# A change to a kernel

A Trainium2 kernel in Tile. Each change is traced through the code before it is run; then its result is given, and at the end why.

## The inputs

From the reference program:

~~~python
D_MODEL = 2048
BATCH = 1
SEQ = 256
DEPTH = 1
GRID_W = 64
MEM_LEN = 256
ATT_HEAD_DIM = 128
ATT_WIDTH = D_MODEL // 2
ATT_HEADS = ATT_WIDTH // ATT_HEAD_DIM
ATT_KV_HEADS = 2
Q_BLOCK = 128
ROPE_THETA = 10000.0
ML_WIDTH = D_MODEL - ATT_WIDTH
ML_HEADS = 4
ML_V_DIM = ML_WIDTH // ML_HEADS
ML_QK_DIM = ML_V_DIM // 2
ML_CHUNK = 64
MIX_WIDTH = ATT_WIDTH + ML_WIDTH
IN_SPLITS = (ATT_WIDTH, ATT_KV_HEADS * ATT_HEAD_DIM, ATT_KV_HEADS * ATT_HEAD_DIM,
             ML_HEADS * ML_QK_DIM, ML_HEADS * ML_QK_DIM, ML_WIDTH, ML_WIDTH,
             2 * ML_HEADS, 2 * ML_HEADS)
IN_TOTAL = sum(IN_SPLITS)
XA_HEADS = 4
XA_HEAD_DIM = D_MODEL // XA_HEADS
PEER_HEADS = 8
PEER_NKEYS = 128
PEER_EXPERTS = PEER_NKEYS * PEER_NKEYS
PEER_TOPK = 16
PEER_QDIM = 256
PEER_BLOCK = 128
ALPHA = (2.0 * DEPTH) ** 0.25
BETA = (8.0 * DEPTH) ** -0.25
LN_EPS = 1e-5
RMS_EPS = 1e-6
kernel_name = "hybrid_attn_mlstm_peer_encoder"
_first_inputs = setup_inputs
~~~

The reference program's inputs, by name, type and shape:

~~~text
x: float32 [1, 256, 2048]
mem: float32 [1, 256, 2048]
w_in: float32 [1, 2048, 4624]
b_igate: float32 [1, 2, 4]
b_fgate: float32 [1, 2, 4]
att_q_norm: float32 [1, 128]
att_k_norm: float32 [1, 128]
ml_norm: float32 [1, 1024]
w_out: float32 [1, 2048, 2048]
ln1_g: float32 [1, 2048]
ln1_b: float32 [1, 2048]
xa_wq: float32 [1, 2048, 2048]
xa_wk: float32 [1, 2048, 2048]
xa_wv: float32 [1, 2048, 2048]
xa_wo: float32 [1, 2048, 2048]
ln2_g: float32 [1, 2048]
ln2_b: float32 [1, 2048]
peer_wq: float32 [1, 2048, 2048]
peer_subkeys: float32 [1, 8, 2, 128, 128]
peer_u: float32 [1, 16384, 2048]
peer_v: float32 [1, 16384, 2048]
ln3_g: float32 [1, 2048]
ln3_b: float32 [1, 2048]
~~~

## The kernel

This version passes the check below.

~~~python
import math
from collections import deque
from contextlib import ExitStack
import concourse.bass as bass
import concourse.tile as tile
from concourse import mybir
from concourse.masks import make_identity
F32 = mybir.dt.float32
F32R = mybir.dt.float32r
U32 = mybir.dt.uint32
AF = mybir.ActivationFunctionType
ALU = mybir.AluOpType
AX = mybir.AxisListType
P = 128
T = 256
NT = 2
D = 2048
KT = D // P
ALPHA = 2.0 ** 0.25
LN_EPS = 1e-5
RMS_EPS = 1e-6
NEG = -1.0e30
HEADS = 8
NQ = 32
LEAD = 12
def body(tc, x, xT, memT, w_inA, w_inB, b_igate, b_fgate, att_q_norm, att_k_norm, ml_norm, w_out,
         ln1_g, ln1_b, xa_wq, xa_wk, xa_wv, xa_wo, ln2_g, ln2_b, lncol,
         peer_wq, subkeysT, peer_uT, peer_v, ln3_g, ln3_b, cos_t, sin_t, out,
         dbg=None, nq=NQ):
    nc = tc.nc
    V, S, G, PE = nc.vector, nc.scalar, nc.gpsimd, nc.tensor
    dbg = dbg or {}
    def dump(name, ap):
        if name in dbg:
            nc.sync.dma_start(dbg[name], ap)
    ctx = ExitStack()
    def pool(name, bufs=1, space=None, stack=ctx):
        kw = {"space": space} if space is not None else {}
        return stack.enter_context(tc.tile_pool(name=name, bufs=bufs, **kw))
    PS = bass.MemoryType.PSUM
    cp = pool("const")
    opB_p = pool("opB")
    acc_p = pool("acc")
    raw_p = pool("raw", 5)
    hi_p = pool("hi", 3)
    lo_p = pool("lo", 3)
    ps_tp = pool("ps_tp", 2, PS)
    ps_ms = pool("ps_ms", 2, PS)
    ps_pj = pool("ps_pj", 4, PS)
    dram = pool("dram", 1, bass.MemoryType.DRAM)
    def tp_tile(name):
        return ps_tp.tile([P, 512], F32, name=name, tag="tp")
    def ms_tile(name):
        return ps_ms.tile([P, 512], F32, name=name, tag="ms")
    def pj_tile(name):
        return ps_pj.tile([P, 512], F32, name=name, tag="pj")
    def raw_tile(name):
        return raw_p.tile([P, 2048], F32, name=name, tag="raw")
    ident = cp.tile([P, P], F32, name="ident")
    make_identity(nc, ident)
    iota = cp.tile([P, P], F32, name="iota")
    G.iota(iota, [[1, P]], channel_multiplier=0, allow_small_or_imprecise_dtypes=True)
    eps_c = cp.tile([P, 2], F32, name="eps_c")
    G.memset(eps_c[:, 0:1], RMS_EPS)
    G.memset(eps_c[:, 1:2], LN_EPS)
    def copy_on(eng, dst, src):
        if eng == 0:
            S.copy(dst, src)
        else:
            V.tensor_copy(dst, src)
    def split(hi, lo, src):
        S.copy(hi, src)
        V.tensor_tensor(lo, src, hi.bitcast(F32), ALU.subtract)
    def rsqrt(dst, src, scale, eps_ap, tmp_pool, n, nm):
        v = tmp_pool.tile([P, n], F32, name=f"rsv_{nm}", tag=f"rsv{n}")
        t = tmp_pool.tile([P, n], F32, name=f"rst_{nm}", tag=f"rst{n}")
        V.tensor_scalar(v, src, scale, eps_ap, ALU.mult, ALU.add)
        S.activation(t, v, AF.Ln)
        S.activation(dst, t, AF.Exp, scale=-0.5)
        V.tensor_tensor(t, dst, dst, ALU.mult)
        V.tensor_tensor(t, t, v, ALU.mult)
        V.tensor_scalar(t, t, -0.5, 1.5, ALU.mult, ALU.add)
        V.tensor_tensor(dst, dst, t, ALU.mult)
    def new_op(p, nm):
        return (p.tile([P, KT, T], F32R, name=nm + "_h", tag="oph"),
                p.tile([P, KT, T], F32R, name=nm + "_l", tag="opl"))
    def op_chunk(op, src, kg, nm):
        xs = raw_tile(f"{nm}s{kg}")[:, :1024].rearrange("p (k t) -> p k t", k=4)
        nc.sync.dma_start(xs, src[kg])
        hv, lv = op[0][:, kg * 4:kg * 4 + 4, :], op[1][:, kg * 4:kg * 4 + 4, :]
        split(hv, lv, xs)
    def proj_gen(op, w, width, nm, consumer, ps_tile=None, before=None):
        ps = [(ps_tile or pj_tile)(f"{nm}_ps{t}") for t in range(NT)]
        for kg in range(4):
            if before is not None:
                before(kg)
            raw = raw_tile(f"{nm}_r{kg}").rearrange("p (k c) -> p k c", k=4)[:, :, :width]
            nc.sync.dma_start(raw, w[kg])
            for k2 in range(2):
                hi = hi_p.tile([P, 1024], F32R, name=f"{nm}_h{kg}{k2}", tag="hi")
                lo = lo_p.tile([P, 1024], F32R, name=f"{nm}_l{kg}{k2}", tag="lo")
                hv = hi.rearrange("p (k c) -> p k c", k=2)[:, :, :width]
                lv = lo.rearrange("p (k c) -> p k c", k=2)[:, :, :width]
                split(hv, lv, raw[:, 2 * k2:2 * k2 + 2, :])
                for kk in range(2):
                    k = kg * 4 + k2 * 2 + kk
                    st, sp = k == 0, k == KT - 1
                    for t in range(NT):
                        s = slice(t * P, (t + 1) * P)
                        PE.matmul(ps[t][:, :width], op[0][:, k, s], hv[:, kk, :], start=st, stop=False)
                        PE.matmul(ps[t][:, :width], op[1][:, k, s], hv[:, kk, :], start=False, stop=False)
                    for t in range(NT):
                        s = slice(t * P, (t + 1) * P)
                        PE.matmul(ps[t][:, :width], op[0][:, k, s], lv[:, kk, :], start=False, stop=sp)
            if kg == 3:
                consumer(ps)
            yield
    side = deque()
    def step(n):
        while n > 0 and side:
            if next(side[0], "end") == "end":
                side.popleft()
            else:
                n -= 1
    def proj(*a, n=0, **k):
        for _ in proj_gen(*a, **k):
            step(n)
    lnc = cp.tile([P, 4, KT], F32, name="lnc")
    nc.scalar.dma_start(lnc, lncol)
    st1 = ExitStack()
    opA_p = pool("opA", 1, None, st1)
    st2 = ExitStack()
    ap_ = pool("attn", 1, None, st2)
    ap2 = pool("attn2", 2, None, st2)
    xop = new_op(opA_p, "xT")
    csr = raw_tile("csr")
    cs = csr[:, :512].rearrange("p (a n c) -> p a n c", a=2, n=NT)
    grow = csr[:, 512:768].rearrange("p (a c) -> p a c", a=2)
    nc.scalar.dma_start(cs[:, 0], cos_t.rearrange("(n p) c -> p n c", p=P))
    nc.scalar.dma_start(cs[:, 1], sin_t.rearrange("(n p) c -> p n c", p=P))
    nc.scalar.dma_start(grow[:, 0, :], att_q_norm.to_broadcast([P, P]))
    nc.scalar.dma_start(grow[:, 1, :], att_k_norm.to_broadcast([P, P]))
    bgate = ap_.tile([P, 16], F32, name="bgate")
    nc.scalar.dma_start(bgate[:, 0:8], b_igate.rearrange("o a b -> o (a b)").to_broadcast([P, 8]))
    nc.scalar.dma_start(bgate[:, 8:16], b_fgate.rearrange("o a b -> o (a b)").to_broadcast([P, 8]))
    tabc = ap_.tile([P, 2, NT, P], F32, name="tabc")
    tabs = ap_.tile([P, 2, NT, P], F32, name="tabs")
    for w_ in range(2):
        V.tensor_tensor(tabc[:, w_], cs[:, 0], grow[:, w_].unsqueeze(1).to_broadcast([P, NT, P]), ALU.mult)
        for hf in range(2):
            dst = tabs[:, w_].rearrange("p n (g h f) -> p n g h f", g=2, h=2)
            sn = cs[:, 1].rearrange("p n (g h f) -> p n g h f", g=2, h=2)
            gr = grow[:, w_].rearrange("p (g h f) -> p g h f", g=2, h=2)
            for n in range(NT):
                V.tensor_tensor(dst[:, n, :, hf, :], sn[:, n, :, hf, :], gr[:, :, 1 - hf, :], ALU.mult)
    mixop = new_op(opB_p, "mixT")
    hA = acc_p.tile([P, NT, D], F32, name="hA", tag="acc")
    hm = hA[:, :, 0:1024]
    mk = ap_.tile([P, NT, 512], F32, name="mk")
    mva = ap_.tile([P, NT, 4, 257], F32, name="mva")
    so = ap_.tile([P, NT, 1024], F32, name="so")
    gt = ap_.tile([P, NT, 16], F32, name="gt")
    G.memset(mva[:, :, :, 256:257], 1.0)
    def to_hA(c0):
        def f(ps):
            for t in range(NT):
                copy_on(t, hA[:, t, c0:c0 + 512], ps[t])
        return f
    def softmax_rows(sp, p, nblk, scale, nm):
        mx = ap2x.tile([P, nblk], F32, name=f"mx{nm}", tag=f"mx{nblk}")
        ls = ap2x.tile([P, nblk], F32, name=f"ls{nm}", tag=f"ls{nblk}")
        V.tensor_reduce(mx, sp, AX.X, ALU.max)
        V.tensor_scalar(mx, mx, -scale, None, ALU.mult)
        for j in range(nblk):
            S.activation(p[:, j, :], sp[:, j, :], AF.Exp, bias=mx[:, j:j + 1], scale=scale,
                         accum_out=ls[:, j:j + 1])
        V.reciprocal(ls, ls)
        for j in range(nblk):
            V.tensor_scalar(p[:, j, :], p[:, j, :], ls[:, j:j + 1], None, ALU.mult)
    ap2x = ap2
    def rope():
        ss = ap_.tile([P, NT, 10], F32, name="ss")
        for tt in range(NT):
            for h in range(10):
                scr = ap2.tile([P, 256], F32, name=f"sq{tt}{h}", tag="sq")
                S.activation(scr[:, :P], hA[:, tt, h * P:(h + 1) * P], AF.Square,
                             accum_out=ss[:, tt, h:h + 1])
            yield
        rs = ap_.tile([P, NT, 10], F32, name="rs")
        rsqrt(rs.rearrange("p a b -> p (a b)"), ss.rearrange("p a b -> p (a b)"),
              1.0 / P, eps_c[:, 0:1], ap_, 20, "qk")
        for tt in range(NT):
            for h0, nh, w_ in ((8, 2, 1), (0, 4, 0), (4, 4, 0)):
                qv = hA[:, tt, h0 * P:(h0 + nh) * P].rearrange("p (h f) -> p h f", h=nh)
                V.tensor_tensor(qv, qv, rs[:, tt, h0:h0 + nh].unsqueeze(2).to_broadcast([P, nh, P]), ALU.mult)
                t1 = ap2.tile([P, 4, P], F32, name=f"rt1_{tt}{h0}", tag="rt1", bufs=1)[:, :nh]
                t2 = ap2.tile([P, 4, P], F32, name=f"rt2_{tt}{h0}", tag="rt2")[:, :nh]
                q6 = qv.rearrange("p h (g a f) -> p h g a f", g=2, a=2)
                t6 = t2.rearrange("p h (g a f) -> p h g a f", g=2, a=2)
                s6 = tabs[:, w_, tt].rearrange("p (g a f) -> p g a f", g=2, a=2)
                for g_ in range(2):
                    for hf in range(2):
                        G.tensor_tensor(t6[:, :, g_, hf, :], q6[:, :, g_, 1 - hf, :],
                                        s6[:, g_, hf, :].unsqueeze(1).to_broadcast([P, nh, 32]), ALU.mult)
                V.tensor_tensor(t1, qv, tabc[:, w_, tt].unsqueeze(1).to_broadcast([P, nh, P]), ALU.mult)
                V.tensor_tensor(qv, t1, t2, ALU.add)
                yield
    def gqa():
        kT = ap_.tile([P, 2, T], F32, name="kT")
        def heads_T(dst, h0, nm):
            tp = tp_tile(nm)
            for j in range(2):
                for tt in range(NT):
                    PE.transpose(tp[:, j * T + tt * P:j * T + (tt + 1) * P],
                                 hA[:, tt, (h0 + j) * P:(h0 + j + 1) * P], ident)
            V.tensor_copy(dst.rearrange("p a b -> p (a b)"), tp)
        heads_T(kT, 8, "kTtp")
        yield
        scale = P ** -0.5
        for hp in range(4):
            kv = hp // 2
            qT = ap2.tile([P, 2, T], F32, name=f"qT{hp}", tag="qT")
            heads_T(qT, hp * 2, f"qTtp{hp}")
            yield
            pts = []
            for tt in range(NT):
                sp = ms_tile(f"gsp{hp}{tt}")
                for j in range(2):
                    PE.matmul(sp[:, j * T:(j + 1) * T], qT[:, j, tt * P:(tt + 1) * P], kT[:, kv, :],
                              start=True, stop=True)
                p = ap2.tile([P, 2, T], F32, name=f"gp{hp}{tt}", tag=f"gp{tt}", bufs=1)
                softmax_rows(sp.rearrange("p (a b) -> p a b", a=2), p, 2, scale, f"g{hp}{tt}")
                pts.append(p)
                yield
            o = ms_tile(f"go{hp}")
            for j in range(2):
                tp = tp_tile(f"gpt{hp}{j}")
                for sc in range(2):
                    for tt in range(NT):
                        PE.transpose(tp[:, sc * T + tt * P:sc * T + (tt + 1) * P],
                                     pts[tt][:, j, sc * P:(sc + 1) * P], ident)
                pT = ap2.tile([P, 2, T], F32, name=f"gpT{hp}{j}", tag="pT")
                copy_on(j, pT.rearrange("p a b -> p (a b)"), tp)
                for sc in range(2):
                    PE.matmul(o[:, j * T:(j + 1) * T], hA[:, sc, 1280 + kv * P:1280 + (kv + 1) * P],
                              pT[:, sc, :], start=sc == 0, stop=sc == 1)
                yield
            split(mixop[0][:, hp * 2:hp * 2 + 2, :], mixop[1][:, hp * 2:hp * 2 + 2, :],
                     o.rearrange("p (a b) -> p a b", a=2))
    ml = {}
    def mgates():
        V.tensor_tensor(gt, gt, bgate.unsqueeze(1).to_broadcast([P, NT, 16]), ALU.add)
        az = ap_.tile([P, NT, 8], F32, name="az")
        zf = gt[:, :, 8:16]
        S.activation(az, zf, AF.Abs)
        S.activation(az, az, AF.Exp, scale=-1.0)
        S.activation(az, az, AF.Ln, bias=1.0)
        V.scalar_tensor_tensor(zf, zf, 0.0, az, ALU.min, ALU.subtract)
        rows = raw_tile("gate_rows")
        li, lf, b = (rows[:4, i * 512:(i + 1) * 512].rearrange("p (a b) -> p a b", a=2) for i in range(3))
        zz = rows[:4, 1536:1536 + T]
        for dst, c0 in ((li, 0), (lf, 8)):
            tp = tp_tile(f"gtp{c0}")
            for d in range(2):
                for tt in range(NT):
                    PE.transpose(tp[:4, d * T + tt * P:d * T + (tt + 1) * P],
                                 gt[:, tt, c0 + 4 * d:c0 + 4 * d + 4], ident)
            V.tensor_copy(dst.rearrange("p a b -> p (a b)"), tp[:4, :])
        nM = ap_.tile([4, 2, T], F32, name="nM")
        eg = lf
        G.memset(zz, 0.0)
        yield
        def dr(a, d):
            return a[:, d, :] if d == 0 else a[:, d, ::-1]
        for d in range(2):
            V.tensor_tensor_scan(dr(b, d), dr(lf, d), zz, 0.0, ALU.add, ALU.add)
        V.tensor_tensor(li, li, b, ALU.subtract)
        for d in range(2):
            V.tensor_tensor_scan(dr(nM, d), dr(li, d), dr(li, d), 0.0, ALU.max, ALU.max)
        V.tensor_tensor(eg, b, nM, ALU.add)
        S.activation(eg.rearrange("p a b -> p (a b)"), eg.rearrange("p a b -> p (a b)"), AF.Exp, scale=-1.0)
        V.tensor_scalar(nM, nM, -1.0, None, ALU.mult)
        yield
        col = ap_.tile([P, 2, 2, NT, 4], F32, name="gcol")
        tp = tp_tile("gcoltp")
        for q, src in ((0, li), (1, eg)):
            for d in range(2):
                for tt in range(NT):
                    o = ((q * 2 + d) * NT + tt) * 4
                    PE.transpose(tp[:, o:o + 4], src[:, d, tt * P:(tt + 1) * P], ident[:4, :4])
        V.tensor_copy(col.rearrange("p a b c d -> p (a b c d)"), tp[:, :32])
        sel = ap_.tile([4, 4, P], F32, name="sel")
        V.tensor_copy(sel, ident[:4, :4].unsqueeze(2).to_broadcast([4, 4, P]))
        msk = ap_.tile([P, 2, P], F32, name="msk")
        G.memset(msk, 0.0)
        G.affine_select(msk[:, 0, :], msk[:, 0, :], pattern=[[1, P]], compare_op=ALU.is_ge, fill=NEG,
                        base=0, channel_multiplier=-1)
        G.affine_select(msk[:, 1, :], msk[:, 1, :], pattern=[[-1, P]], compare_op=ALU.is_ge, fill=NEG,
                        base=0, channel_multiplier=1)
        ml.update(nM=nM, col=col, sel=sel, msk=msk)
        mss = ap_.tile([P, NT, 4], F32, name="mss")
        ml.update(hm=hm, mss=mss)
        yield
    def mlstm(h):
        nM, col, sel, msk, hm, mss = (ml[k] for k in ("nM", "col", "sel", "msk", "hm", "mss"))
        qkT = ap2.tile([P, 2, T], F32, name=f"mqkT{h}", tag="mqkT")
        tp = tp_tile(f"mqkp{h}")
        for tt in range(NT):
            PE.transpose(tp[:, tt * P:(tt + 1) * P], hA[:, tt, 1536 + h * P:1536 + (h + 1) * P], ident)
            PE.transpose(tp[:, T + tt * P:T + (tt + 1) * P], mk[:, tt, h * P:(h + 1) * P], ident)
        S.copy(qkT.rearrange("p a b -> p (a b)"), tp)
        sT = ms_tile(f"msT{h}")
        for st in range(2):
            PE.matmul(sT[:, st * T:(st + 1) * T], qkT[:, 1, st * P:(st + 1) * P], qkT[:, 0, :],
                      start=True, stop=True)
        sS = ap2.tile([P, 2, T], F32, name=f"msS{h}", tag="msS", bufs=1)
        S.activation(sS.rearrange("p a b -> p (a b)"), sT, AF.Copy, scale=P ** -0.5)
        yield
        W = []
        for d in range(2):
            bc = tp_tile(f"mbc{h}{d}")
            PE.matmul(bc[:, :T], sel[:, h, :], nM[:, d, :], start=True, stop=True)
            dd = ap2.tile([P, 3, P], F32, name=f"mD{h}{d}", tag="mD")
            V.tensor_tensor(dd[:, 0:2, :], bc[:, :T].rearrange("p (a b) -> p a b", a=2),
                            msk[:, d, :].unsqueeze(1).to_broadcast([P, 2, P]), ALU.add)
            for st in range(2):
                S.activation(dd[:, st, :], dd[:, st, :], AF.Exp, bias=col[:, 0, d, st, h:h + 1])
            so_, to_ = (0, 1) if d == 0 else (1, 0)
            S.activation(dd[:, 2, :], bc[:, to_ * P:(to_ + 1) * P], AF.Exp, bias=col[:, 0, d, so_, h:h + 1])
            for st in range(2):
                V.tensor_tensor(dd[:, st, :], sS[:, st, st * P:(st + 1) * P], dd[:, st, :], ALU.mult)
            V.tensor_tensor(dd[:, 2, :], sS[:, so_, to_ * P:(to_ + 1) * P], dd[:, 2, :], ALU.mult)
            W.append(dd)
            yield
        for tt in range(NT):
            ps = []
            for d in range(2):
                o = ms_tile(f"mo{h}{tt}{d}")
                off = (d == 0 and tt == 1) or (d == 1 and tt == 0)
                PE.matmul(o[:, :257], W[d][:, tt, :], mva[:, tt, h, :], start=True, stop=not off)
                if off:
                    PE.matmul(o[:, :257], W[d][:, 2, :], mva[:, 1 - tt, h, :], start=False, stop=True)
                r = ap2.tile([P, 1], F32, name=f"mr{h}{tt}{d}", tag=f"mr{d}")
                V.tensor_tensor(r, o[:, 256:257], col[:, 1, d, tt, h:h + 1], ALU.max)
                V.scalar_tensor_tensor(r, o[:, 256:257], -1.0, r, ALU.mult, ALU.max)
                V.reciprocal(r, r)
                hv = hm[:, tt, h * 256:(h + 1) * 256]
                if d == 0:
                    S.activation(hv, o[:, :256], AF.Copy, scale=r)
                else:
                    V.scalar_tensor_tensor(hv, o[:, :256], r, hv, ALU.mult, ALU.add)
            scr = ap2.tile([P, 256], F32, name=f"msq{h}{tt}", tag="sq")
            S.activation(scr, hv, AF.Square, accum_out=mss[:, tt, h:h + 1])
            yield
    def mlstm_out():
        hm, mss = ml["hm"], ml["mss"]
        rs = ap_.tile([P, NT, 4], F32, name="mrs")
        rsqrt(rs.rearrange("p a b -> p (a b)"), mss.rearrange("p a b -> p (a b)"),
              1.0 / 256, eps_c[:, 0:1], ap_, 8, "ml")
        for tt in range(NT):
            for h in range(4):
                c = slice(h * 256, (h + 1) * 256)
                V.scalar_tensor_tensor(hm[:, tt, c], hm[:, tt, c], rs[:, tt, h:h + 1], so[:, tt, c],
                                       ALU.mult, ALU.mult)
        for kp in range(4):
            tp = tp_tile(f"mltp{kp}")
            for j in range(2):
                for tt in range(NT):
                    k = kp * 2 + j
                    PE.transpose(tp[:, j * T + tt * P:j * T + (tt + 1) * P], hm[:, tt, k * P:(k + 1) * P], ident)
            sl = slice(8 + kp * 2, 10 + kp * 2)
            split(mixop[0][:, sl, :], mixop[1][:, sl, :], tp.rearrange("p (a b) -> p a b", a=2))
    mlrow = raw_tile("mlrow")
    def sig(dst, src):
        S.activation(dst, src, AF.Exp, scale=-1.0)
    def sig2(c):
        for tt in range(NT):
            V.tensor_scalar(so[:, tt, c], so[:, tt, c], 1.0, None, ALU.add)
            V.reciprocal(so[:, tt, c], so[:, tt, c])
            G.tensor_tensor(so[:, tt, c], so[:, tt, c], mlrow[:, c], ALU.mult)
    def c_mk(ps):
        for t in range(NT):
            copy_on(t, mk[:, t, :], ps[t])
    def c_mv(h0):
        def f(ps):
            for t in range(NT):
                copy_on(t, mva[:, t, h0:h0 + 2, 0:256], ps[t].rearrange("p (a b) -> p a b", a=2))
        return f
    def c_g(ps):
        for t in range(NT):
            V.tensor_copy(gt[:, t, :], ps[t][:, 248:264])
        side.append(mgates())
        for t in range(NT):
            sig(so[:, t, 776:1024], ps[t][:, 0:248])
        sig2(slice(776, 1024))
    def c_mo(c0, w):
        def f(ps):
            for t in range(NT):
                sig(so[:, t, c0:c0 + w], ps[t][:, :w])
            sig2(slice(c0, c0 + w))
        return f
    def xchunk(kg):
        op_chunk(xop, xT, kg, "x")
        if kg == 3:
            nc.scalar.dma_start(mlrow[:, :1024], ml_norm.to_broadcast([P, 1024]))
    proj(xop, w_inB[1], 264, "pg", c_g, before=xchunk)
    proj(xop, w_inA[2], 512, "p2", to_hA(1024), n=1)
    proj(xop, w_inA[0], 512, "p0", to_hA(0), n=1)
    proj(xop, w_inA[1], 512, "p1", to_hA(512), n=1)
    side.append(rope())
    side.append(gqa())
    proj(xop, w_inA[3], 512, "p3", to_hA(1536), n=2)
    proj(xop, w_inA[4], 512, "p4", c_mk, n=2)
    proj(xop, w_inA[5], 512, "p5", c_mv(0), n=2)
    side.append(mlstm(0))
    side.append(mlstm(1))
    proj(xop, w_inA[6], 512, "p6", c_mv(2), n=3)
    side.append(mlstm(2))
    side.append(mlstm(3))
    proj(xop, w_inA[7], 512, "p7", c_mo(0, 512), n=4)
    proj(xop, w_inB[0], 264, "p8", c_mo(512, 264), n=4)
    step(1000)
    mlstm_out()
    dump("att_h", mixop[0].bitcast(F32))
    dump("att_l", mixop[1].bitcast(F32))
    st2.close()
    st2 = ExitStack()
    cr_ = pool("cross", 1, None, st2)
    cr2 = pool("cross2", 2, None, st2)
    ap2x = cr2
    res = acc_p.tile([P, NT, D], F32, name="res1", tag="acc")
    for tt in range(NT):
        nc.sync.dma_start(res[:, tt, :], x[0, tt * P:(tt + 1) * P, :])
    def add_res(bn, blk):
        def f(ps):
            c = slice(blk * 512, (blk + 1) * 512)
            for t in range(NT):
                V.scalar_tensor_tensor(res[:, t, c], res[:, t, c], ALPHA, ps[t], ALU.mult, ALU.add)
                V.bn_stats(bn[:, t, blk, :], res[:, t, c])
        return f
    def ln_stats(bn, nm, pl):
        mv = pl.tile([P, NT, 2], F32, name=f"mv{nm}", tag="lnmv")
        rs = pl.tile([P, NT], F32, name=f"lrs{nm}", tag="lnrs")
        nb = pl.tile([P, NT], F32, name=f"lnb{nm}", tag="lnnb")
        for t in range(NT):
            V.bn_aggr(mv[:, t, :], bn[:, t])
        rsqrt(rs, mv[:, :, 1], 1.0, eps_c[:, 1:2], pl, NT, f"ln{nm}")
        V.scalar_tensor_tensor(nb, mv[:, :, 0], -1.0, rs, ALU.mult, ALU.mult)
        return rs, nb, mv
    def ln_to_op(op, bn, li_, nm, pl, pl2):
        rs, nb, mv = ln_stats(bn, nm, pl)
        for blk in range(4):
            c = slice(blk * 512, (blk + 1) * 512)
            S.activation(res[:, 0, c], res[:, 0, c], AF.Identity, bias=nb[:, 0:1], scale=rs[:, 0:1])
            V.tensor_scalar(res[:, 1, c], res[:, 1, c], rs[:, 1:2], nb[:, 1:2], ALU.mult, ALU.add)
            for kp in range(2):
                tp = tp_tile(f"{nm}tp{blk}{kp}")
                tm = pl2.tile([P, 2, T], F32, name=f"{nm}tm{blk}{kp}", tag="lntm")
                k0 = blk * 4 + kp * 2
                for j in range(2):
                    for tt in range(NT):
                        PE.transpose(tp[:, j * T + tt * P:j * T + (tt + 1) * P],
                                     res[:, tt, (k0 + j) * P:(k0 + j + 1) * P], ident)
                for j in range(2):
                    V.tensor_scalar(tm[:, j, :], tp[:, j * T:(j + 1) * T],
                                    lnc[:, 2 * li_, k0 + j:k0 + j + 1], lnc[:, 2 * li_ + 1, k0 + j:k0 + j + 1],
                                    ALU.mult, ALU.add)
                hv, lv = op[0][:, k0:k0 + 2, :], op[1][:, k0:k0 + 2, :]
                S.copy(hv, tm)
                V.tensor_tensor(lv, tm, hv.bitcast(F32), ALU.subtract)
    def ln_res(g_row, b_row, nm):
        gr = raw_tile(f"{nm}g")
        br = raw_tile(f"{nm}b")
        nc.sync.dma_start(gr, g_row.to_broadcast([P, D]))
        nc.sync.dma_start(br, b_row.to_broadcast([P, D]))
        for t in range(NT):
            G.tensor_tensor(res[:, t, :], res[:, t, :], gr, ALU.mult)
            G.tensor_tensor(res[:, t, :], res[:, t, :], br, ALU.add)
    bn1 = cr_.tile([P, NT, 4, 6], F32, name="bn1")
    for blk in range(4):
        proj(mixop, w_out[blk], 512, f"wo{blk}", add_res(bn1, blk))
    x1op = new_op(opB_p, "x1T")
    ln_to_op(x1op, bn1, 0, "l1", cr_, cr2)
    mop = new_op(opA_p, "memT")
    for kg in range(4):
        op_chunk(mop, memT, kg, "m")
    ckT = cr_.tile([P, KT, T], F32, name="ckT")
    cv = cr_.tile([P, NT, D], F32, name="cv")
    def block_T(dst, ps, nm):
        kb = cr2.tile([P, NT, 512], F32, name=f"kb{nm}", tag="kb")
        for t in range(NT):
            copy_on(t, kb[:, t, :], ps[t])
        for kp in range(2):
            tp = tp_tile(f"{nm}btp{kp}")
            for j in range(2):
                for tt in range(NT):
                    PE.transpose(tp[:, j * T + tt * P:j * T + (tt + 1) * P],
                                 kb[:, tt, (kp * 2 + j) * P:(kp * 2 + j + 1) * P], ident)
            copy_on(kp, dst[:, kp * 2:kp * 2 + 2, :], tp.rearrange("p (a b) -> p a b", a=2))
    for blk in range(4):
        proj(mop, xa_wk[blk], 512, f"wk{blk}",
             lambda ps, blk=blk: block_T(ckT[:, blk * 4:blk * 4 + 4, :], ps, f"k{blk}"))
    def c_v(blk):
        def f(ps):
            for t in range(NT):
                copy_on(t, cv[:, t, blk * 512:(blk + 1) * 512], ps[t])
        return f
    for blk in range(4):
        proj(mop, xa_wv[blk], 512, f"wv{blk}", c_v(blk))
    ln_res(ln1_g, ln1_b, "l1r")
    oop = new_op(opA_p, "oT")
    def cross_head(h):
        def f(ps):
            qT = cr2.tile([P, 4, T], F32, name=f"cqT{h}", tag="cqT")
            block_T(qT, ps, f"q{h}")
            sp = ms_tile(f"csp{h}")
            for tt in range(NT):
                for k in range(4):
                    PE.matmul(sp[:, tt * T:(tt + 1) * T], qT[:, k, tt * P:(tt + 1) * P], ckT[:, h * 4 + k, :],
                              start=k == 0, stop=k == 3)
            p = cr2.tile([P, 2, T], F32, name=f"cp{h}", tag="cp")
            softmax_rows(sp.rearrange("p (a b) -> p a b", a=2), p, 2, 512 ** -0.5, f"c{h}")
            tp = tp_tile(f"cpt{h}")
            for sc in range(2):
                for tt in range(NT):
                    PE.transpose(tp[:, sc * T + tt * P:sc * T + (tt + 1) * P],
                                 p[:, tt, sc * P:(sc + 1) * P], ident)
            pT = cr2.tile([P, 2, T], F32, name=f"cpT{h}", tag="cpT")
            S.copy(pT.rearrange("p a b -> p (a b)"), tp)
            for kp in range(2):
                o = ms_tile(f"co{h}{kp}")
                for j in range(2):
                    c0 = h * 512 + (kp * 2 + j) * P
                    for sc in range(2):
                        PE.matmul(o[:, j * T:(j + 1) * T], cv[:, sc, c0:c0 + P], pT[:, sc, :],
                                  start=sc == 0, stop=sc == 1)
                sl = slice(h * 4 + kp * 2, h * 4 + kp * 2 + 2)
                split(oop[0][:, sl, :], oop[1][:, sl, :], o.rearrange("p (a b) -> p a b", a=2))
        return f
    for h in range(4):
        proj(x1op, xa_wq[h], 512, f"wq{h}", cross_head(h))
    bn2 = cr_.tile([P, NT, 4, 6], F32, name="bn2")
    for blk in range(4):
        proj(oop, xa_wo[blk], 512, f"wx{blk}", add_res(bn2, blk))
    x2op = new_op(opB_p, "x2T")
    ln_to_op(x2op, bn2, 1, "l2", cr_, cr2)
    dump("x2_h", x2op[0].bitcast(F32))
    dump("x2_l", x2op[1].bitcast(F32))
    st2.close()
    st1.close()
    stU = ExitStack()
    ghp = pool("gh", min(LEAD, nq), None, stU)
    sm_ = pool("small", 1, None, stU)
    gd = dram.tile([P, 16, P, 16], F32, name="gate_dram")
    stA = ExitStack()
    ta = pool("topA", 1, None, stA)
    ta2 = pool("topA2", 2, None, stA)
    toh = pool("toh", 6, None, stA)
    skT = ta.tile([P, 16, P], F32, name="skT")
    nc.sync.dma_start(skT, subkeysT)
    slT = ta.tile([P, 3, T], F32, name="slT")
    tvs = [ta.tile([P, 16, 16], F32, name=f"tv{t}") for t in range(NT)]
    tis = [ta.tile([P, 16, 16], U32, name=f"ti{t}") for t in range(NT)]
    def top16(vals, idx, src, scratch):
        V.max(vals[:, 0:8], src)
        V.max_index(idx[:, 0:8], vals[:, 0:8], src)
        V.match_replace(scratch, vals[:, 0:8], src, -3.0e38)
        V.max(vals[:, 8:16], scratch)
        V.max_index(idx[:, 8:16], vals[:, 8:16], scratch)
    def topk1(blk, tt, sS):
        for j in range(4):
            scr = ta2.tile([P, P], F32, name=f"scr{blk}{tt}{j}", tag="scr")
            top16(tvs[tt][:, blk * 4 + j, :], tis[tt][:, blk * 4 + j, :], sS[:, j, :], scr)
            if j % 2:
                yield
    def c_pq(blk):
        def f(ps):
            qbT = raw_tile(f"pqb{blk}")
            qb = qbT[:, :1024].rearrange("p (n c) -> p n c", n=NT)
            for t in range(NT):
                copy_on(t, qb[:, t, :], ps[t])
            qT = qbT[:, 1024:].rearrange("p (k t) -> p k t", k=4)
            for kp in range(2):
                tp = tp_tile(f"pqtp{blk}{kp}")
                for j in range(2):
                    for tt in range(NT):
                        PE.transpose(tp[:, j * T + tt * P:j * T + (tt + 1) * P],
                                     qb[:, tt, (kp * 2 + j) * P:(kp * 2 + j + 1) * P], ident)
                copy_on(0, qT[:, kp * 2:kp * 2 + 2, :], tp.rearrange("p (a b) -> p a b", a=2))
            for tt in range(NT):
                sp = ms_tile(f"pss{blk}{tt}")
                for j in range(4):
                    PE.matmul(sp[:, j * P:(j + 1) * P], qT[:, j, tt * P:(tt + 1) * P], skT[:, blk * 4 + j, :],
                              start=True, stop=True)
                sS = ta2.tile([P, 4, P], F32, name=f"psS{blk}{tt}", tag="psS")
                S.copy(sS.rearrange("p a b -> p (a b)"), sp)
                side.append(topk1(blk, tt, sS))
        return f
    for blk in range(4):
        proj(x2op, peer_wq[blk], 512, f"pq{blk}", c_pq(blk), n=1)
    ln_res(ln2_g, ln2_b, "l2r")
    ghs = {}
    def Ugen(q):
        def done(h):
            g = ghp.tile([P, NT, 512], F32, name=f"gh{q}", tag="gh")
            for t in range(NT):
                S.activation(g[:, t, :], h[t], AF.Gelu)
            ghs[q] = g
        return proj_gen(x2op, peer_uT[q], 512, f"u{q}", done, ps_tile=pj_tile if q < LEAD else ms_tile)
    def topk2(tt):
        iF, jF, bS = (ta2.tile([P, HEADS, 16], F32, name=f"{n}{tt}", tag=n) for n in ("iF", "jF", "bS"))
        tf = ta2.tile([P, 16, 16], F32, name=f"tf{tt}", tag="tf")
        V.tensor_copy(tf, tis[tt])
        tvv = tvs[tt].rearrange("p (h c) a -> p h c a", c=2)
        tff = tf.rearrange("p (h c) a -> p h c a", c=2)
        for hp in range(4):
            cand = ta2.tile([P, 2, 16, 16], F32, name=f"cand{tt}{hp}", tag="cand")
            pos = ta2.tile([P, 2, 16], U32, name=f"pos{tt}{hp}", tag="pos")
            for j in range(2):
                h = hp * 2 + j
                V.tensor_tensor(cand[:, j], tvv[:, h, 0, :].unsqueeze(2).to_broadcast([P, 16, 16]),
                                tvv[:, h, 1, :].unsqueeze(1).to_broadcast([P, 16, 16]), ALU.add)
                scr = ta2.tile([P, 256], F32, name=f"scc{tt}{h}", tag="scc")
                top16(bS[:, h, :], pos[:, j, :], cand[:, j].rearrange("p a b -> p (a b)"), scr)
                yield
            ab = ta2.tile([P, 2, 2, 16], U32, name=f"ab{tt}{hp}", tag="ab")
            V.tensor_scalar(ab[:, 0], pos, 4, None, ALU.logical_shift_right)
            V.tensor_scalar(ab[:, 1], pos, 15, None, ALU.bitwise_and)
            abf = ta2.tile([P, 2, 2, 16], F32, name=f"abf{tt}{hp}", tag="abf")
            V.tensor_copy(abf, ab)
            for c, dst in ((0, iF), (1, jF)):
                eq = ta2.tile([P, 32, 16], F32, name=f"eq{tt}{hp}{c}", tag="eq")
                V.tensor_tensor(eq, abf[:, c].rearrange("p h k -> p (h k)").unsqueeze(2).to_broadcast([P, 32, 16]),
                                iota[:, :16].unsqueeze(1).to_broadcast([P, 32, 16]), ALU.is_equal)
                for j in range(2):
                    ev = eq[:, j * 16:(j + 1) * 16, :]
                    G.tensor_tensor(ev, ev, tff[:, hp * 2 + j, c, :].unsqueeze(1).to_broadcast([P, 16, 16]),
                                    ALU.mult)
                V.tensor_reduce(dst[:, hp * 2:hp * 2 + 2, :].rearrange("p h k -> p (h k)"), eq, AX.X, ALU.add)
            yield
        mxs = ta2.tile([P, HEADS], F32, name=f"mxs{tt}", tag="mxs")
        V.tensor_copy(mxs, bS[:, :, 0])
        V.tensor_tensor(bS, bS, mxs.unsqueeze(2).to_broadcast([P, HEADS, 16]), ALU.subtract)
        S.activation(bS, bS, AF.Exp)
        V.tensor_reduce(mxs, bS, AX.X, ALU.add)
        V.reciprocal(mxs, mxs)
        V.tensor_tensor(bS, bS, mxs.unsqueeze(2).to_broadcast([P, HEADS, 16]), ALU.mult)
        tp = tp_tile(f"sltp{tt}")
        for i, src in enumerate((iF, jF, bS)):
            PE.transpose(tp[:, i * P:(i + 1) * P], src.rearrange("p h k -> p (h k)"), ident)
        V.tensor_copy(slT[:, :, tt * P:(tt + 1) * P], tp[:, :3 * P].rearrange("p (a b) -> p a b", a=3))
        V.tensor_scalar(niT[:, tt * P:(tt + 1) * P], slT[:, 0, tt * P:(tt + 1) * P], -1.0, None, ALU.mult)
        yield
    niT = ta.tile([P, T], F32, name="niT")
    def gates(tt):
        for tch in range(tt * 8, tt * 8 + 8):
            stg = raw_tile(f"stg{tch}").rearrange("p (i t) -> p i t", i=P)
            for t4 in range(4):
                gp = ms_tile(f"gp{tch}_{t4}")
                for t1 in range(4):
                    t = tch * 16 + t4 * 4 + t1
                    ohj = toh.tile([P, P], F32, name=f"ohj{t}", tag="ohj")
                    ohi = toh.tile([P, P], F32, name=f"ohi{t}", tag="ohi")
                    V.tensor_scalar(ohj, iota, slT[:, 1, t:t + 1], slT[:, 2, t:t + 1], ALU.is_equal, ALU.mult)
                    if t1 % 2:
                        S.activation(ohi, iota, AF.Abs, bias=niT[:, t:t + 1])
                        S.activation(ohi, ohi, AF.Relu, bias=1.0, scale=-1.0)
                    else:
                        V.tensor_scalar(ohi, iota, slT[:, 0, t:t + 1], None, ALU.is_equal)
                    PE.matmul(gp[:, t1 * P:(t1 + 1) * P], ohj, ohi, start=True, stop=True)
                S.copy(stg[:, :, t4 * 4:(t4 + 1) * 4].rearrange("p i t -> p t i"),
                       gp.rearrange("p (t i) -> p t i", t=4))
                yield
            nc.sync.dma_start(gd[:, tch], stg)
    for tt in range(NT):
        side.append(topk2(tt))
        side.append(gates(tt))
    for q in range(min(LEAD, nq)):
        for _ in Ugen(q):
            step(2)
    step(1000)
    dump("slT", slT)
    stA.close()
    stV = ExitStack()
    gp_ = pool("gate", 2, None, stV)
    aop = pool("aop", 2, None, stV)
    atp = pool("at", 2, None, stV)
    Gt = {}
    am = {}
    def Agen(q):
        if q % 2 == 0:
            gg = gp_.tile([P, 16, 8, 16], F32, name=f"G{q}", tag="G")
            nc.sync.dma_start(gg, gd[:, :, q * 4:q * 4 + 8, :])
            Gt[0] = gg
        gg = Gt[0]
        ah = aop.tile([P, 4, T], F32R, name=f"ah{q}", tag="ah")
        al = aop.tile([P, 4, T], F32R, name=f"al{q}", tag="al")
        for b in range(2):
            tp = tp_tile(f"ta{q}_{b}")
            for a in range(2):
                for t in range(NT):
                    PE.transpose(tp[:, a * T + t * P:a * T + (t + 1) * P],
                                 ghs[q][:, t, (2 * b + a) * P:(2 * b + a + 1) * P], ident)
            at = atp.tile([P, 2, T], F32, name=f"at{q}_{b}", tag="at")
            i0 = (q % 2) * 4 + 2 * b
            for a in range(2):
                V.tensor_tensor(at[:, a, :].rearrange("p (c t) -> p c t", c=16),
                                tp[:, a * T:(a + 1) * T].rearrange("p (c t) -> p c t", c=16),
                                gg[:, :, i0 + a, :], ALU.mult)
            sl = slice(2 * b, 2 * b + 2)
            S.copy(ah[:, sl, :], at)
            V.tensor_tensor(al[:, sl, :], at, ah[:, sl, :].bitcast(F32), ALU.subtract)
        am[q] = (ah, al)
        ghs.pop(q)
    def Vhalf(q, half):
        free = q >= nq - LEAD and half == 1
        o = [[(ms_tile if free and t == 0 else pj_tile)(f"o{t}{c}_{q}{half}") for c in range(2)] for t in range(NT)]
        ah, al = am[q]
        for ip in range(2):
            v = raw_tile(f"v{q}_{half}_{ip}").rearrange("p (i d) -> p i d", i=2)
            nc.sync.dma_start(v, peer_v[q, half, ip])
            for ii in range(2):
                a = ip * 2 + ii
                vh = hi_p.tile([P, 1024], F32R, name=f"vh{q}{half}{a}", tag="hi")
                vl = lo_p.tile([P, 1024], F32R, name=f"vl{q}{half}{a}", tag="lo")
                S.copy(vh, v[:, ii, :])
                V.tensor_tensor(vl, v[:, ii, :], vh.bitcast(F32), ALU.subtract)
                st, sp = a == 0, a == 3
                for t in range(NT):
                    s = slice(t * P, (t + 1) * P)
                    for c in range(2):
                        dd = slice(c * 512, (c + 1) * 512)
                        PE.matmul(o[t][c], ah[:, a, s], vh[:, dd], start=st, stop=False)
                        PE.matmul(o[t][c], al[:, a, s], vh[:, dd], start=False, stop=False)
                for t in range(NT):
                    s = slice(t * P, (t + 1) * P)
                    for c in range(2):
                        dd = slice(c * 512, (c + 1) * 512)
                        PE.matmul(o[t][c], ah[:, a, s], vl[:, dd], start=False, stop=sp)
        for t in range(NT):
            for c in range(2):
                dd = slice(half * 1024 + c * 512, half * 1024 + (c + 1) * 512)
                if q == 0:
                    V.scalar_tensor_tensor(res[:, t, dd], res[:, t, dd], ALPHA, o[t][c], ALU.mult, ALU.add)
                else:
                    V.tensor_tensor(res[:, t, dd], res[:, t, dd], o[t][c], ALU.add)
                if q == nq - 1:
                    V.bn_stats(bn3[:, t, half * 2 + c, :], res[:, t, dd])
    bn3 = sm_.tile([P, NT, 4, 6], F32, name="bn3")
    for q in range(nq):
        ug = Ugen(q + LEAD) if q + LEAD < nq else iter(())
        Agen(q)
        for half in range(2):
            Vhalf(q, half)
            next(ug, None)
            next(ug, None)
    rs, nb, mv = ln_stats(bn3, "l3", sm_)
    gr = raw_tile("l3g")
    br = raw_tile("l3b")
    nc.sync.dma_start(gr, ln3_g.to_broadcast([P, D]))
    nc.sync.dma_start(br, ln3_b.to_broadcast([P, D]))
    for blk in range(4):
        c = slice(blk * 512, (blk + 1) * 512)
        for t in range(NT):
            S.activation(res[:, t, c], res[:, t, c], AF.Identity, bias=nb[:, t:t + 1], scale=rs[:, t:t + 1])
            V.tensor_tensor(res[:, t, c], res[:, t, c], gr[:, c], ALU.mult)
            (G if t else V).tensor_tensor(res[:, t, c], res[:, t, c], br[:, c], ALU.add)
            nc.sync.dma_start(out[0, t * P:(t + 1) * P, c], res[:, t, c])
    stV.close()
    stU.close()
    ctx.close()
_OUTS = [((1, 256, 2048), 'float32')]
def _rope_tables():
    import numpy as np
    t = np.arange(256)
    inv = (np.float32(10000.0) ** (-np.arange(32, dtype=np.float32) / np.float32(32))).astype(np.float32)
    ang_r = (t // 64).astype(np.float32)[:, None] * inv
    ang_c = (t % 64).astype(np.float32)[:, None] * inv
    cos = np.concatenate([np.cos(ang_r), np.cos(ang_r), np.cos(ang_c), np.cos(ang_c)], 1)
    sin = np.concatenate([-np.sin(ang_r), np.sin(ang_r), -np.sin(ang_c), np.sin(ang_c)], 1)
    return cos.astype(np.float32), sin.astype(np.float32)
def _layout(inputs):
    import numpy as np
    a = {k: np.asarray(v) for k, v in inputs.items()}
    def blocks(w, width):
        return w.reshape(4, 4, P, -1, width).transpose(3, 0, 2, 1, 4)
    def cols(m):
        return m[0].T.reshape(4, 4, P, T).transpose(0, 2, 1, 3)
    r = {"x": a["x"], "xT": cols(a["x"]), "memT": cols(a["mem"]),
         "w_inA": blocks(a["w_in"][0][:, :4096], 512), "w_inB": blocks(a["w_in"][0][:, 4096:], 264)}
    for n in ("b_igate", "b_fgate", "att_q_norm", "att_k_norm", "ml_norm"):
        r[n] = a[n]
    r["w_out"] = blocks(a["w_out"][0], 512)
    for n in ("ln1_g", "ln1_b"):
        r[n] = a[n]
    for n in ("xa_wq", "xa_wk", "xa_wv", "xa_wo"):
        r[n] = blocks(a[n][0], 512)
    for n in ("ln2_g", "ln2_b"):
        r[n] = a[n]
    r["lncol"] = np.stack([a[n].reshape(KT, P).T for n in ("ln1_g", "ln1_b", "ln2_g", "ln2_b")], 1)
    r["peer_wq"] = blocks(a["peer_wq"][0], 512)
    r["subkeysT"] = a["peer_subkeys"][0].reshape(16, P, P).transpose(2, 0, 1)
    r["peer_uT"] = a["peer_u"][0].reshape(NQ, 512, 4, 4, P).transpose(0, 2, 4, 3, 1)
    r["peer_v"] = a["peer_v"][0].reshape(NQ, 2, 2, P, 2, 1024).transpose(0, 4, 1, 3, 2, 5)
    for n in ("ln3_g", "ln3_b"):
        r[n] = a[n]
    r["cos"], r["sin"] = _rope_tables()
    return {n: np.ascontiguousarray(v) for n, v in r.items()}
def kernel(**inputs):
    import numpy as _np
    import concourse.bacc as _bacc
    import concourse.tile as _tile
    from concourse import mybir as _mybir
    from concourse.bass_utils import run_bass_kernel_spmd as _run
    nc = _bacc.Bacc("TRN2", target_bir_lowering=False, num_devices=1)
    arrays, args = {}, []
    for name, a in _layout(inputs).items():
        arrays[f"in_{name}_dram"] = a
        args.append(nc.dram_tensor(f"in_{name}_dram", a.shape, _mybir.dt.from_np(a.dtype), kind="ExternalInput").ap())
    for i, (shape, dtype) in enumerate(_OUTS):
        dt = _mybir.dt.from_np(_np.dtype(dtype))
        args.append(nc.dram_tensor(f"out_{i}_dram", shape, dt, kind="ExternalOutput").ap())
    with _tile.TileContext(nc) as tc:
        body(tc, *args)
    r = _run(nc, [arrays], core_ids=[0])
    got = tuple(r.results[0][f"out_{i}_dram"] for i in range(len(_OUTS)))
    return got[0]
~~~

## The check

Each version is built for the chip and then run in the instruction-level simulator with its race detector on. The run must end, and the outputs must be finite and agree with the reference within bounds. A version can fail by a data race, a semaphore race, a deadlock, NaN or inf, wrong values, a read of memory that it has not written, or a refusal by the build. The simulator fills memory that was never written with NaN and refuses most reads of bytes that still belong to an earlier tile. Tile gives a tile its slot at its first write; tiles of one tag take their slots in the order in which the code first writes them, while other ready work may be reordered; a deadlock over slots is found when the kernel is built.

## Change 1, to the kernel above

~~~diff
--- before.py
+++ after.py
@@ -22,7 +22,7 @@
 NEG = -1.0e30
 HEADS = 8
 NQ = 32
-LEAD = 12
+LEAD = 10
 def body(tc, x, xT, memT, w_inA, w_inB, b_igate, b_fgate, att_q_norm, att_k_norm, ml_norm, w_out,
          ln1_g, ln1_b, xa_wq, xa_wk, xa_wv, xa_wo, ln2_g, ln2_b, lncol,
          peer_wq, subkeysT, peer_uT, peer_v, ln3_g, ln3_b, cos_t, sin_t, out,
@@ -113,18 +113,25 @@
                         s = slice(t * P, (t + 1) * P)
                         PE.matmul(ps[t][:, :width], op[0][:, k, s], lv[:, kk, :], start=False, stop=sp)
             if kg == 3:
-                consumer(ps)
+                late.append(lambda: consumer(ps))
             yield
+    late = deque()
     side = deque()
-    def step(n):
-        while n > 0 and side:
-            if next(side[0], "end") == "end":
-                side.popleft()
+    def flush():
+        while late:
+            late.popleft()()
+    def step(n, q=side):
+        flush()
+        while n > 0 and q:
+            if next(q[0], "end") == "end":
+                q.popleft()
             else:
                 n -= 1
     def proj(*a, n=0, **k):
-        for _ in proj_gen(*a, **k):
-            step(n)
+        g = proj_gen(*a, **k)
+        for i, _ in enumerate(g):
+            if i < 3:
+                step(n)
     lnc = cp.tile([P, 4, KT], F32, name="lnc")
     nc.scalar.dma_start(lnc, lncol)
     st1 = ExitStack()
@@ -407,16 +414,13 @@
     proj(xop, w_inA[2], 512, "p2", to_hA(1024), n=1)
     proj(xop, w_inA[0], 512, "p0", to_hA(0), n=1)
     proj(xop, w_inA[1], 512, "p1", to_hA(512), n=1)
-    side.append(rope())
-    side.append(gqa())
-    proj(xop, w_inA[3], 512, "p3", to_hA(1536), n=2)
-    proj(xop, w_inA[4], 512, "p4", c_mk, n=2)
-    proj(xop, w_inA[5], 512, "p5", c_mv(0), n=2)
-    side.append(mlstm(0))
-    side.append(mlstm(1))
-    proj(xop, w_inA[6], 512, "p6", c_mv(2), n=3)
-    side.append(mlstm(2))
-    side.append(mlstm(3))
+    late.append(lambda: side.extend([rope(), gqa()]))
+    proj(xop, w_inA[3], 512, "p3", to_hA(1536), n=3)
+    proj(xop, w_inA[4], 512, "p4", c_mk, n=3)
+    proj(xop, w_inA[5], 512, "p5", c_mv(0), n=3)
+    late.append(lambda: side.extend([mlstm(0), mlstm(1)]))
+    proj(xop, w_inA[6], 512, "p6", c_mv(2), n=4)
+    late.append(lambda: side.extend([mlstm(2), mlstm(3)]))
     proj(xop, w_inA[7], 512, "p7", c_mo(0, 512), n=4)
     proj(xop, w_inB[0], 264, "p8", c_mo(512, 264), n=4)
     step(1000)
@@ -479,6 +483,7 @@
     bn1 = cr_.tile([P, NT, 4, 6], F32, name="bn1")
     for blk in range(4):
         proj(mixop, w_out[blk], 512, f"wo{blk}", add_res(bn1, blk))
+    flush()
     x1op = new_op(opB_p, "x1T")
     ln_to_op(x1op, bn1, 0, "l1", cr_, cr2)
     mop = new_op(opA_p, "memT")
@@ -507,6 +512,7 @@
         return f
     for blk in range(4):
         proj(mop, xa_wv[blk], 512, f"wv{blk}", c_v(blk))
+    flush()
     ln_res(ln1_g, ln1_b, "l1r")
     oop = new_op(opA_p, "oT")
     def cross_head(h):
@@ -539,9 +545,11 @@
         return f
     for h in range(4):
         proj(x1op, xa_wq[h], 512, f"wq{h}", cross_head(h))
+    flush()
     bn2 = cr_.tile([P, NT, 4, 6], F32, name="bn2")
     for blk in range(4):
         proj(oop, xa_wo[blk], 512, f"wx{blk}", add_res(bn2, blk))
+    flush()
     x2op = new_op(opB_p, "x2T")
     ln_to_op(x2op, bn2, 1, "l2", cr_, cr2)
     dump("x2_h", x2op[0].bitcast(F32))
@@ -555,7 +563,7 @@
     stA = ExitStack()
     ta = pool("topA", 1, None, stA)
     ta2 = pool("topA2", 2, None, stA)
-    toh = pool("toh", 6, None, stA)
+    toh = pool("toh", 16, None, stA)
     skT = ta.tile([P, 16, P], F32, name="skT")
     nc.sync.dma_start(skT, subkeysT)
     slT = ta.tile([P, 3, T], F32, name="slT")
@@ -653,10 +661,20 @@
         yield
     niT = ta.tile([P, T], F32, name="niT")
     def gates(tt):
+        pend = deque()
+        def finish():
+            tch, t4, stg, ohs = pend.popleft()
+            gp = ms_tile(f"gp{tch}_{t4}")
+            for t1, (ohj, ohi) in enumerate(ohs):
+                PE.matmul(gp[:, t1 * P:(t1 + 1) * P], ohj, ohi, start=True, stop=True)
+            S.copy(stg[:, :, t4 * 4:(t4 + 1) * 4].rearrange("p i t -> p t i"),
+                   gp.rearrange("p (t i) -> p t i", t=4))
+            if t4 == 3:
+                nc.sync.dma_start(gd[:, tch], stg)
         for tch in range(tt * 8, tt * 8 + 8):
             stg = raw_tile(f"stg{tch}").rearrange("p (i t) -> p i t", i=P)
             for t4 in range(4):
-                gp = ms_tile(f"gp{tch}_{t4}")
+                ohs = []
                 for t1 in range(4):
                     t = tch * 16 + t4 * 4 + t1
                     ohj = toh.tile([P, P], F32, name=f"ohj{t}", tag="ohj")
@@ -667,18 +685,29 @@
                         S.activation(ohi, ohi, AF.Relu, bias=1.0, scale=-1.0)
                     else:
                         V.tensor_scalar(ohi, iota, slT[:, 0, t:t + 1], None, ALU.is_equal)
-                    PE.matmul(gp[:, t1 * P:(t1 + 1) * P], ohj, ohi, start=True, stop=True)
-                S.copy(stg[:, :, t4 * 4:(t4 + 1) * 4].rearrange("p i t -> p t i"),
-                       gp.rearrange("p (t i) -> p t i", t=4))
+                    ohs.append((ohj, ohi))
+                pend.append((tch, t4, stg, ohs))
+                if len(pend) > 2:
+                    finish()
                 yield
-            nc.sync.dma_start(gd[:, tch], stg)
-    for tt in range(NT):
-        side.append(topk2(tt))
-        side.append(gates(tt))
+        while pend:
+            finish()
+    side2 = deque()
+    late.append(lambda: side.append(topk2(0)))
+    late_gates = [0]
+    def lead_step(n, k):
+        step(n)
+        if not side and late_gates[0] < NT:
+            side2.append(gates(late_gates[0]))
+            late_gates[0] += 1
+            if late_gates[0] < NT:
+                side.append(topk2(late_gates[0]))
+        step(k, side2)
     for q in range(min(LEAD, nq)):
-        for _ in Ugen(q):
-            step(2)
-    step(1000)
+        for i, _ in enumerate(Ugen(q)):
+            lead_step(1, 2 if q < 7 else 3)
+    while side or side2:
+        lead_step(1, 2)
     dump("slT", slT)
     stA.close()
     stV = ExitStack()
@@ -749,23 +778,35 @@
     bn3 = sm_.tile([P, NT, 4, 6], F32, name="bn3")
     for q in range(nq):
         ug = Ugen(q + LEAD) if q + LEAD < nq else iter(())
-        Agen(q)
+        if q == 0:
+            Agen(q)
         for half in range(2):
+            if half == 1 and q + 1 < nq:
+                Agen(q + 1)
             Vhalf(q, half)
             next(ug, None)
             next(ug, None)
-    rs, nb, mv = ln_stats(bn3, "l3", sm_)
+        flush()
     gr = raw_tile("l3g")
     br = raw_tile("l3b")
     nc.sync.dma_start(gr, ln3_g.to_broadcast([P, D]))
     nc.sync.dma_start(br, ln3_b.to_broadcast([P, D]))
-    for blk in range(4):
-        c = slice(blk * 512, (blk + 1) * 512)
-        for t in range(NT):
-            S.activation(res[:, t, c], res[:, t, c], AF.Identity, bias=nb[:, t:t + 1], scale=rs[:, t:t + 1])
+    for t in range(NT):
+        mv = sm_.tile([P, 2], F32, name=f"mv3{t}")
+        rs = sm_.tile([P, 1], F32, name=f"rs3{t}")
+        nb = sm_.tile([P, 1], F32, name=f"nb3{t}")
+        V.bn_aggr(mv, bn3[:, t])
+        rsqrt(rs, mv[:, 1:2], 1.0, eps_c[:, 1:2], sm_, 1, f"l3{t}")
+        V.scalar_tensor_tensor(nb, mv[:, 0:1], -1.0, rs, ALU.mult, ALU.mult)
+        for blk in range(4):
+            c = slice(blk * 512, (blk + 1) * 512)
+            if blk % 2 == 0:
+                S.activation(res[:, t, c], res[:, t, c], AF.Identity, bias=nb, scale=rs)
+            else:
+                V.tensor_scalar(res[:, t, c], res[:, t, c], rs, nb, ALU.mult, ALU.add)
             V.tensor_tensor(res[:, t, c], res[:, t, c], gr[:, c], ALU.mult)
-            (G if t else V).tensor_tensor(res[:, t, c], res[:, t, c], br[:, c], ALU.add)
-            nc.sync.dma_start(out[0, t * P:(t + 1) * P, c], res[:, t, c])
+            (V if blk % 2 else G).tensor_tensor(res[:, t, c], res[:, t, c], br[:, c], ALU.add)
+            (nc.scalar if blk % 2 else nc.sync).dma_start(out[0, t * P:(t + 1) * P, c], res[:, t, c])
     stV.close()
     stU.close()
     ctx.close()
~~~

### Trace

1. The hunks, in order.
- `LEAD` 12 to 10: `gh` slots, and the q bounds that pick `pj` or `ms`.
- `proj_gen` puts `consumer(ps)` on `late`; `step` runs `flush()` first; `proj` steps only at i < 3. Touches `pj`.
- `rope`/`gqa`/`mlstm` are appended through `late`, with other n.
- `flush()` after the wo, wv, wq and wx loops.
- `toh` 6 to 16 buffers.
- `gates` keeps up to three groups in `pend`; touches `ohj`, `ohi`, `ms`, `raw`, `gd`.
- Lead loop: `side2`, `lead_step`, drain loop.
- V loop: `Agen(q + 1)` before `Vhalf(q, 1)`; `flush()` per q.
- Tail: layer norm per t, new `mv3`/`rs3`/`nb3` tiles, some stores from `nc.scalar`.

2. Can a late consumer lose its PSUM bank? Each `proj` takes two `pj` tiles out of four. Projection m leaves its consumer on `late`; kg 0 of m+1 writes the other pair, then `step` flushes. Projection m+2 writes first after that, so its slots have readers already traced. The lambda closes over `consumer` and `ps` of its own generator frame, so nothing is rebound. Banks are 2 + 2 + 4 = 8, unchanged.

3. Does any reader now come before its data?
- `c_g` runs at p2's kg 0. It needs `mlrow`, whose DMA was traced in `xchunk(3)` during pg. It then appends `mgates`.
- After p1, `late` is [to_hA(512), extend]; p3's kg 0 runs them in that order, so `rope` sees columns 0 to 1535.
- `mlstm(0)` and `mlstm(1)` follow `c_mv(0)`; `mlstm(2)` and `mlstm(3)` follow `c_mv(2)`. p3's and p4's consumers ran earlier.
- `hm` overlays columns 0 to 1023 of `hA`; `gqa`, its last q reader, precedes `mlstm` in the one queue.
- `step(1000)` flushes p8 and drains before `mlstm_out()`.

No reader moves ahead of its writer here.

4. The phase boundaries. wo3's `add_res` is flushed before `ln_to_op` reads `bn1` and `res`. wk3's `block_T` runs at wv0's kg 0, before any `cross_head` reads `ckT`. wv3 is flushed before `ln_res`. `cross_head(0)` writes `oop` over `mop`'s slots at wq1's kg 0, when all wv matmuls are traced. wq3 and wx3 are flushed before their results are read. At `st2.close()` nothing is left on `late`.

5. `c_pq` and `psS` (two slots). Each block creates two `topk1` generators of two yields, four steps of work. The old code gave four steps between consumers; now there are three. By hand: pq1 kg 0 flushes c_pq(0) and steps A1, A2, B1 fit in pq1; pq2 kg 0 flushes c_pq(1) before B2 of block 0. So the copy into the second `psS` of block 1 is traced before the last reads of a tile whose slot it needs. Is that a slot deadlock? The release depends on all accessors. The pending reads are `V.max`, `V.max_index` and `match_replace` on an `sS` already written; they need only `scr` slots, which are first written in trace order, and no `ms`, `raw` or new `psS` tile. They are ready while the copy is blocked, so they can go first. Block 3, flushed in u0's kg 0, has the same shape with block 2's reads pending. There is a backward edge but no cycle.

6. The lead loop. `late` is [c_pq(3), append topk2(0)] at u0's first `lead_step`, so topk2(0) follows every `topk1`. About 7 topk1 steps and 13 topk2 steps remain; around call 21 `side` empties, and `gates(0)` is appended only then, after `slT` and `niT` columns 0 to 127 are written. topk2(1) goes on `side` in the same call, and `gates(1)` follows its end. The drain ends only with both queues empty, and the second gates generator is appended in the very call that empties `side`. Each U generator gets a `lead_step` after kg 3, so `ghs[q]` exists at once.

7. `gates` with `pend`. Groups 0, 1 and 2 write 12 `ohj` and 12 `ohi`; the third push calls `finish`, leaving 8. The peak is 12 of 16. `stg` travels in the tuple; its first write is the copy in `finish`, the DMA follows t4 == 3, and the last two groups are finished after the loop. `gates(0)` ends before `gates(1)` begins. All 16 `gd[:, tch]` are written before `Agen` reads.

8. Space for the lead phase, in bytes per partition: const 1312, opB 32768, acc 16384, raw 40960, hi and lo 24576, sum 116000. `gh` 10 × 4096 = 40960 gives 156960. small at most 448 (bn3 192, six statistic tiles and two rsqrt tiles at 32) gives 157408. topA is 8192 + 3072 + 4096 + 1024 = 16384, giving 173792. topA2 is 2 × 10912 = 21824, giving 195616. `toh` 2 × 16 × 512 = 16384 gives 212000. The Trainium skill's SBUF page leaves 224 − 16, about 208 KiB, so about 212,800. It fits with about 800 bytes over; the old total was near 209950. The V phase needs 36864 in place of 54592.

9. V loop. At q = 0, Agen(0), Vhalf(0,0), Agen(1), Vhalf(0,1). Two `ah`/`al` pairs are live in two slots; Agen(q+2) is traced after Vhalf(q,1). `gg` is reloaded at even q after the odd reader. gh(q+10) is written by the flush ending q, when slots q and q+1 have had their readers. Mid, q = 21: Ugen(31) uses the two `ms` tiles, flushed at the end. q = 22 is the first with `free`, and no U remains. Last, q = 31: no Agen.

10. Tail. `bn_aggr(mv, bn3[:, t])` keeps its [P,2] and [P,4,6] shapes; `rsqrt` gets n = 1. `bias=nb, scale=rs` are [P,1] SBUF operands, and passing a whole [P,1] tile as `scale=r` already occurs in `mlstm`. GpSimd touches SBUF only. Stores from ACT are plain fp32 copies, and they write distinct column blocks of `out`; each follows its add through the tracked `res` bytes.

11. Weighing: no certain fault. The riskiest new access is the `psS` copy traced before the last reads of the tile in its slot; it closes because those `topk1` reads, on tiles written by `S.copy(sS.rearrange("p a b -> p (a b)"), sp)`, are independently ready. The space margin of about 800 bytes comes second. The forecast is a pass, with deadlock or a space refusal as the remaining doubts.

Verdict before the run: it passes the check (chance of passing: 82 in 100).

### Result

The version passed the check.

## Why change 1 passed

A near version read memory that it had not written, or went out of bounds:

~~~text
RuntimeError: Attempt to read data for sbuf tensor ti0_5623 (id: 828) accessed memory that's potentially conflicting with
  - cv_2966 (line 493, 
~~~

From that version to this one:

~~~diff
--- before.py
+++ after.py
@@ -694,5 +694,5 @@
             finish()
     side2 = deque()
-    side.append(topk2(0))
+    late.append(lambda: side.append(topk2(0)))
     late_gates = [0]
     def lead_step(n, k):
~~~

The easiest place to break was the handover from `topk1` to `topk2`. The change defers every consumer, so when the last `peer_wq` projection ends, `c_pq(3)` is still on `late` and its two `topk1` generators are not yet on `side`.

The line `late.append(lambda: side.append(topk2(0)))` puts the append behind `c_pq(3)` in the same first-in, first-out queue. The first `lead_step` flushes both, so `side` holds the rest of block 2, then block 3's two generators, then `topk2(0)`.

The near version had `side.append(topk2(0))`. That put `topk2(0)` ahead of block 3. Its `V.tensor_copy(tf, tis[tt])`, the only read of `tis` in the code, then came before `top16` wrote rows 12 to 15 of `tis[0]`. The message names `ti0` as the tensor read and `cv`, a tile of the closed cross pool, as what those bytes conflict with. The cut message does not print the reading instruction; that copy is it by the code.

Deciding rule, from the code and the check: a read must be traced after the writes that supply it, and most reads of bytes that still belong to an earlier tile are refused. In the kernel before the change, `consumer(ps)` ran inside `proj_gen`, so a direct append was already late enough.

On a chip. No chip run of this version is shown, and a pass in the simulator leaves that open.

The trace in hindsight. Step 6 decided it: "topk2(0) follows every `topk1`", from the order of the two entries on `late`. Recounted, its 7 + 13 steps and the emptying in call 21 hold.

One number slips, in step 8: "The old total was near 209950". The old small pool holds 192 + 5 × 32 = 352 bytes, so the old total is 209856. The new total of 212000 recounts correctly, and the margin is about 800 bytes.

Step 11 ranked the `psS` backward edge as riskiest; the near run shows the queue order was the fragile place. The pass settles the doubts over `psS` slots and space.

To carry over. When a change defers a callback that itself enqueues work, check that everything enqueued afterwards and reading that work's results is deferred through the same queue, behind the callback, or is enqueued only after that queue has been flushed.
